# A change to a kernel

A Trainium2 kernel in raw Bass. Each change is traced through the code before it is run; then its result is given, and at the end why.

## The inputs

From the reference program:

~~~python
D_MODEL = 1024
BATCH = 1
SEQ = 256
DEPTH = 2
N_MIXERS = 2
HEAD_DIM = 64
N_HEADS = D_MODEL // HEAD_DIM
N_RWKV = (DEPTH + 1) // 2
N_MOBA = DEPTH // 2
DECAY_LORA = max(32, int(round(1.8 * D_MODEL ** 0.5 / 32)) * 32)
AAA_LORA = max(32, int(round(1.8 * D_MODEL ** 0.5 / 32)) * 32)
GATE_LORA = max(32, int(round(0.6 * D_MODEL ** 0.8 / 32)) * 32)
GN_EPS = HEAD_DIM * 1e-5
MOBA_BLOCK = 256
MOBA_TOPK = 3
Q_CHUNK = 128
ROPE_THETA = 10000.0
D_FF = -(-8 * D_MODEL // (3 * 256)) * 256
ALPHA = (2 * DEPTH) ** 0.25
BETA = (8 * DEPTH) ** -0.25
LN_EPS = 1e-5
DEPTH_2 = 1
N_MEM = 256
D_MIX = D_MODEL
ML_HEADS = 4
ML_DH = D_MIX // 2 // ML_HEADS
ML_W = ML_HEADS * ML_DH
ML_CHUNK = 64
CONV_W = 4
FX_HEADS = 8
FX_DH = (D_MIX - ML_W) // FX_HEADS
FX_W = FX_HEADS * FX_DH
Q_BLOCK = 128
X_HEADS = 4
X_DH = D_MODEL // X_HEADS
D_FF_2 = 4 * D_MODEL
EPS = 1e-6
IN_SIZES = (2 * ML_W, ML_W, ML_W, ML_HEADS, ML_HEADS, FX_W, FX_W, FX_W, FX_HEADS)
def setup_inputs(seed=0):
    out = dict(first_inputs(seed))
    for name, value in second_inputs(seed + 1).items():
        if name != "x":
            out[name + "_2"] = value
    return out
def setup_inputs(seed=0):
    import zlib
    import numpy as np
    out = dict(_drawn_inputs(seed))
    spreads = {}
    factors = {'rwkv_w1': 7.351,
     'rwkv_w2': 7.217,
     'rwkv_a0': 5.047,
     'rwkv_k_k': 7.266,
     'rwkv_k_a': 4.284,
     'rwkv_gn_g': 4.895,
     'rwkv_gn_b': 7.794,
     'ml_conv_b_2': 8.0,
     'ml_b_i_2': 64.0,
     'ml_b_f_2': 31.176,
     'fx_b_f_2': 26.648,
     'ln_x_2': 5.053,
     'ln_mem_2': 3.577}
    for name, (base, spread) in spreads.items():
        noise = np.random.default_rng([zlib.crc32(name.encode()), seed]).standard_normal(out[name].shape)
        drawn = base * np.exp(spread * noise) if base else spread * noise
        out[name] = __import__('jax').numpy.asarray(drawn.astype(out[name].dtype))
    for name, factor in factors.items():
        out[name] = (out[name] * factor).astype(out[name].dtype)
    return out
~~~

## The kernel

This version passes the check below. Parts that the changes do not touch are left out, as marked.

~~~python
from contextlib import ExitStack
import numpy as np
import concourse.bass as bass
from concourse import mybir
F32 = mybir.dt.float32
F32R = mybir.dt.float32r
ALU = mybir.AluOpType
ACT = mybir.ActivationFunctionType
AX_X = mybir.AxisListType.X
P = 128
T = 256
TT = T // P
C = 1024
KT = C // P
HD = 64
NEG = -1.0e30
# ... lines 17 to 29 left out
HB = 64
NL = 6
def constants():
# ... lines 33 to 51 left out
    low = np.where(j <= i, 0.0, NEG)
# ... lines 53 to 56 left out
def weight_plan():
# ... lines 58 to 63 left out
    def tall(src, layer, n):
# ... lines 65 to 110 left out
    at, out = 0, {}
# ... lines 112 to 120 left out
LORA_B = GLORA - P
GB = 3 * LORA_B
RS = 44
def build(nc, d, out, upto=99):
    plan, first = weight_plan()
    n_slabs = len(plan)
    with ExitStack() as ctx:
        def sb(name, shape, dt=F32, where=None):
            return (where or ctx).enter_context(nc.sbuf_tensor(name, shape, dt))
        def sem(name):
            return ctx.enter_context(nc.semaphore(name))
        ps = ctx.enter_context(nc.psum_tensor("ps", [P, 8, 512], F32))
# ... lines 133 to 135 left out
        x_tm = sb("x_tm", [P, TT, C])
        mix_hi = sb("mix_hi", [P, KT, T], F32R)
        mix_lo = sb("mix_lo", [P, KT, T], F32R)
        cols_b, n_b = const_columns("base")
# ... lines 140 to 142 left out
        mv = sb("mv", [P, TT, 2])
        sd = sb("sd", [P, TT])
        rstd = sb("rstd", [P, TT])
# ... lines 146 to 154 stand in the diff
            ar = sb("ar", [P, KT, TT, 2, P], where=a_rw)
            k_fm, r_fm = (ar[:, :, :, n, :].rearrange("p a t c -> p (a t) c") for n in range(2))
            rk_sel = sb("rk_sel", [P, KT, 2], where=a_rw)
            one_less_ka = sb("one_less_ka", [P, KT], where=a_rw)
            v_tm = sb("v_tm", [P, TT, C], where=a_rw)
# ... lines 160 to 213 left out
        x_hi = sb("x_hi", [P, KT, T], F32R, a_m)
        x_lo = sb("x_lo", [P, KT, T], F32R, a_m)
        xn = sb("xn", [P, TT, C], where=a_m)
# ... lines 217 to 228 left out
        with ExitStack() as a:
# ... lines 230 to 233 left out
            ln1_gain, ln1_offset = (sb(n, [P, KT], where=a) for n in ("ln1_gain", "ln1_offset"))
# ... lines 235 to 243 left out
        with ExitStack() as a:
# ... lines 245 to 252 left out
            bias = sb("bias", [P, 4, 3 * P], where=a)
# ... lines 254 to 274 left out
        hi_done, lo_done, slab_done = sem("hi_done"), sem("lo_done"), sem("slab_done")
        dve_step, act_step, pool_step = sem("dve_step"), sem("act_step"), sem("pool_step")
# ... lines 277 to 286 left out
        def slab_hi(i):
            return spare_hi[:, :] if i in SPARE else w_hi[:, slot(i), :]
        def slab_lo(i):
            return spare_lo[:, :] if i in SPARE else w_lo[:, slot(i), :]
# ... lines 291 to 301 left out
        def wview(w, kind):
            return w.rearrange("p (k n) -> p k n", k=8 if kind == "wide" else 2)
# ... lines 304 to 371 left out
        stat_ready, sd_ready, xn_ready, tr_ready, xfm_ready, xhi_ready, xlo_ready, xtm_ready = (
            sem(n) for n in ("stat_ready", "sd_ready", "xn_ready", "tr_ready", "xfm_ready", "xhi_ready",
# ... lines 374 to 386 left out
            sem(n) for n in ("conv_ready", "silu_ready", "gate_mm", "gate_abs", "gate_ln", "gate_rows", "gate_tr",
                             "gate_cols", "em_ready"))
# ... lines 389 to 395 stand in the diff
        mem_loaded, final_ready = sem("mem_loaded"), sem("final_ready")
        NORMS = [
# ... lines 398 to 400 left out
            ("lnx", ("ln_x_2", 0), None, 2, False), ("ln2", ("ln2_2", 0), None, 2, False),
            ("final", None, None, 2, False)]
# ... lines 403 to 412 stand in the diff
            return ps[:, feature_bank(q, k), T * (k % 2):T * (k % 2) + T]
        FFN = {"ffn0": (first["ffn0"], 11, 0, 2, 3), "ffn1": (first["ffn1"], 11, 11, 2, 3), "ff2": (first["ff2"], 16, 22, 6, 2)}
# ... lines 415 to 432 left out
        def tok(t):
            return slice(P * t, P * t + P)
        def pcol(name, n=0):
            return par[:, PCOL[name] + n:PCOL[name] + n + 1]
        def chain(eng, s):
            count = [0]
            def link(ins):
                count[0] += 1
                ins.then_inc(s, 1)
                eng.wait_ge(s, count[0])
# ... lines 443 to 445 left out
        def _(sp):
# ... lines 447 to 469 left out
            for g in range(1, 4):
                if g == 3:
                    sp.wait_ge(chain_ready, chain_at(2, C_Y1) + 1)
                    sp.dma_start(x_tm[:, :, :], d["x"]).then_inc(x_loaded, 16)
# ... lines 474 to 485 left out
            for n, (t, at) in enumerate(((0, slice(0, C)), (1, slice(0, 512)), (1, slice(512, C)))):
                sp.wait_ge(final_ready, n + 1)
                sp.dma_start(out[:, t, at], xn[:, t, at]).then_inc(out_stored, 16)
            sp.wait_ge(out_stored, 48)
        @block.scalar
        def _(act):
            link = chain(act, act_step)
            def hi(i, r=0, per=0):
# ... lines 494 to 496 left out
                if held_before(i) is not None:
                    act.wait_ge(slab_done, held_before(i) + 1 + r * per)
# ... lines 499 to 503 left out
                nc.scalar.copy(slab_hi(i), w_raw[:, i % RAW, :]).then_inc(hi_done, 1)
            def take_proj(i):
                act.wait_ge(slab_done, i + 1)
# ... lines 507 to 562 left out
            act.wait_ge(slab_done, 4)
# ... lines 564 to 580 left out
            def key_scale(g):
# ... lines 582 to 585 left out
                for m in range(2):
                    ins = nc.scalar.activation(kmod[:, 2 * m:2 * m + 2, :], av[:, 4 * g + 2 * m:4 * g + 2 * m + 2, :], ACT.Identity,
                                               scale=pcol("rwkv_k_a", 2 * g + m),
                                               bias=one_less_ka[:, 2 * g + m:2 * g + m + 1])
# ... lines 590 to 600 left out
            def decay(g):
                for m in range(2):
                    ins = nc.scalar.activation(mid_step[:, m:m + 1], mid_plus[:, 2 * m + 1:2 * m + 2], ACT.Identity, scale=-1.0,
                                               bias=mid_plus[:, 2 * m:2 * m + 1])
                link(ins)
                nc.scalar.activation(first_decay[:, :], mid_plus[:, :], ACT.Exp)
                for m in range(2):
                    nc.scalar.activation(sdec[:, g, m:m + 1], cum[:, 2 * m, P - 1:P], ACT.Exp, scale=-DECAY,
                                         bias=mid_step[:, m:m + 1])
# ... lines 610 to 612 left out
            def hi_half(i, q, signal=None):
                act.wait_ge(raw_loaded[i % RAW], 16 * (i // RAW + 1))
                act.wait_ge(slab_done, held_before(i) + 1)
                at = slice(1024 * q, 1024 * q + 1024)
                if i in HALVES:
                    for m in range(2):
                        ins = nc.scalar.copy(halves_placed(slab_hi(i)[:, at], m), halves_first(w_raw[:, i % RAW, at], m))
                else:
                    ins = nc.scalar.copy(slab_hi(i)[:, at], w_raw[:, i % RAW, at])
                if q:
                    ins.then_inc(hi_done, 1)
                elif signal:
                    ins.then_inc(signal, 1)
# ... lines 626 to 655 left out
            def chain_step(g, k):
                z = chain_bank(g, k)
                low, high = slice(0, HB), slice(HB, P)
# ... lines 659 to 771 left out
            def deviation(q, t):
                e = NORMS[q][3]
                act.wait_ge(stat_ready, STATS_BEFORE[q] + t + 1)
                nc.scalar.activation(sd[:, t:t + 1], mv[:, t, 1:2], ACT.Sqrt, bias=eps_c[:, e:e + 1]).then_inc(sd_ready, 1)
            def squares_of_all(q, t, src):
                e = NORMS[q][3]
                link(nc.scalar.activation(xn[:, t, :], src[:, t, :], ACT.Square, accum_out=square[:, t:t + 1]))
                nc.scalar.activation(sd[:, t:t + 1], square[:, t:t + 1], ACT.Sqrt, scale=1.0 / C,
                                     bias=eps_c[:, e:e + 1]).then_inc(sd_ready, 1)
            def squares_of_half(q, n):
                e = NORMS[q][3]
                act.wait_ge(stat_ready, STATS_BEFORE[q] + n + 2)
                at = slice(512 * n, 512 * n + 512)
                link(nc.scalar.activation(xn[:, 1, at], x_tm[:, 1, at], ACT.Square, accum_out=square[:, 1 + n:2 + n]))
                if n:
                    nc.scalar.activation(sd[:, 1:2], square[:, 2:3], ACT.Sqrt, scale=1.0 / C,
                                         bias=square[:, 3:4]).then_inc(sd_ready, 1)
                else:
                    link(nc.scalar.activation(square[:, 3:4], square[:, 1:2], ACT.Identity, scale=1.0 / C,
                                              bias=eps_c[:, e:e + 1]))
            def normalized(q, t, src):
                act.wait_ge(rstd_ready, 2 * q + t + 1)
                at = slice(512, C) if t else slice(0, C)
                if NORMS[q][4]:
                    ins = nc.scalar.activation(xn[:, t, at], src[:, t, at], ACT.Identity, scale=rstd[:, t:t + 1],
# ... lines 797 to 803 stand in the diff
                if q not in BY_PARTS and q != 5:
                    return nc.scalar.activation(x_hi[:, k, :], feature_tile(q, k), ACT.Copy, scale=pcol(g_at[0], g_at[1] + k))
                if q == 4:
                    return nc.scalar.activation(x_fm[:, k, :], feature_tile(q, k), ACT.Identity,
                                                scale=ln1_gain[:, k:k + 1], bias=ln1_offset[:, k:k + 1])
                if b_at:
# ... lines 810 to 815 stand in the diff
                if q not in BY_PARTS:
# ... lines 817 to 846 stand in the diff
                    squares_of_all(q, 0, x_tm)
                    for n in range(2):
                        squares_of_half(q, n)
                    return
                features(q)
                if second:
                    hi_half(second, 1)
                    hi(second + 1)
            def squares_of_residual():
                junk = x_fm[:, :, :].rearrange("p (t a) c -> p t (a c)", t=TT)
                for t in range(TT):
                    act.wait_ge(residual_ready, t + 1)
                    link(nc.scalar.activation(junk[:, t], x_tm[:, t, :], ACT.Square, accum_out=square[:, t:t + 1]))
                    nc.scalar.activation(factor_dev[:, t:t + 1], square[:, t:t + 1], ACT.Sqrt, scale=1.0 / C,
                                         bias=eps_c[:, 2:3]).then_inc(sd_ready, 1)
            def load_gain(which, layer, q):
                if q:
                    act.wait_ge(xtm_ready, 2 * q)
                else:
                    act.wait_ge(slab_done, first["rkv"] + 12)
# ... lines 867 to 870 left out
            def ffn(name):
                s0, n, h0, per, rounds = FFN[name]
                slabs = per * (2 if name == "ff2" else 3)
                def step(j, r=0):
                    up, down = ffn_slabs(name, j)
                    if j < n:
                        act.wait_ge(slab_done, up[0] + 1 + r * slabs)
# ... lines 878 to 888 left out
                        if j >= 2:
                            act.wait_ge(slab_done, ffn_slabs(name, j - 1)[1] + 1 + r * slabs)
# ... lines 891 to 904 left out
            def take(n, i, dst, scale=1.0):
                act.wait_ge(slab_done, i + 1)
# ... lines 907 to 919 left out
            def take_o(o, bank, o_sb, f2, ready=None):
                act.wait_ge(o_ready, ready or o + 1)
# ... lines 922 to 926 left out
                nc.scalar.copy(mix_hi[:, f2, :], z).then_inc(o_taken, 1)
# ... lines 928 to 967 left out
            act.wait_ge(slab_done, first["moba_o"] + 4)
# ... lines 969 to 978 left out
            def take_scaled(name, j, dst, func=ACT.Copy):
                n = P_FIRST[name] + j
                act.wait_ge(slab_done, first[name] + j + 1)
# ... lines 982 to 997 left out
            nc.scalar.activation(za[:, :], za[:, :], ACT.Ln, bias=1.0).then_inc(gate_ln, 1)
# ... lines 999 to 1012 left out
            nc.scalar.activation(conv_out[:, :, :], conv_out[:, :, :], ACT.Silu).then_inc(silu_ready, 1)
            takes("fx_qk", 4, lambda j: (fx_q, fx_k)[j // 2][:, 2 * (j % 2):2 * (j % 2) + 2, :],
# ... lines 1015 to 1021 stand in the diff
            def take_memory(n):
                j = n % 4
                act.wait_ge(slab_done, memory_slab(n) + 1)
# ... lines 1025 to 1030 left out
            for u in range(4):
                act.wait_ge(row_taken, u + 1)
                nc.scalar.activation(bias[:, u, :], bias[:, u, :], ACT.Exp).then_inc(w_ready, 1)
# ... lines 1034 to 1042 left out
            nc.scalar.activation(ml_rs[:, :], ml_rs[:, :], ACT.Sqrt, scale=1.0 / P, bias=eps_c[:, 2:3]).then_inc(ml_sd, 1)
# ... lines 1044 to 1048 left out
            for b in range(2):
                act.wait_ge(ml_fm, b + 1)
                nc.scalar.copy(mix_hi[:, 2 * b:2 * b + 2, :], se_o[:, :, :]).then_inc(o_taken, 1)
# ... lines 1052 to 1096 left out
        def _(pool):
# ... lines 1098 to 1149 left out
            plink(tt(offset, offset, over(gn_b[:, :], TT), ALU.add))
# ... lines 1151 to 1153 left out
            def gain_offset(q, t, n):
                at = slice(512 * n, 512 * n + 512)
                plink(nc.gpsimd.tensor_tensor(x_tm[:, t, at], xn[:, t, at], gain[:, 0, at], ALU.mult))
# ... lines 1157 to 1163 stand in the diff
                    for n in range(2):
                        if q == 1:
                            pool.wait_ge(o_ready, t + 1)
# ... lines 1167 to 1172 stand in the diff
                    pool.wait_ge(p_taken, P_FIRST[name] + j + 1)
                    if name == "ml_qk":
                        part = conv_in[:, 2 * j:2 * j + 2, 3:T + 3]
# ... lines 1176 to 1179 left out
        def _(dve):
# ... lines 1181 to 1186 left out
            def lo(i, r=0, per=0):
# ... lines 1188 to 1196 left out
                V.tensor_tensor(slab_lo(i), w_raw[:, i % RAW, :], slab_hi(i).bitcast(F32),
                                ALU.subtract).then_inc(lo_done, 1)
# ... lines 1199 to 1212 left out
            def mix_low(n, q, dst, high, k=slice(0, KT)):
                dve.wait_ge(mix_hi_done, n + 1 + (k.stop == KT))
                V.tensor_tensor(dst[:, k, :], mixed[:, q % 2, k, :], high[:, k, :].bitcast(F32),
                                ALU.subtract).then_inc(mix_lo_done, 1)
# ... lines 1217 to 1240 left out
            dve.wait_ge(slab_done, 4)
# ... lines 1242 to 1250 left out
            def decays(g):
# ... lines 1252 to 1257 left out
                V.tensor_tensor_scan(flat(cum), rc("reset"), flat(sw[:, k4, :]), 0.0, ALU.mult, ALU.add).then_inc(cum_ready, 1)
# ... lines 1259 to 1280 left out
            def y_variance(g):
                dve.wait_ge(ysq_ready, g + 1)
                V.tensor_reduce(yvar[:, :], y_sq[:, :, :], AX_X, ALU.add).then_inc(yvar_ready, 1)
            def mix_out_low(g, k=S_YT):
                wait_side(dve, side_at(g, k))
                f = slice(0, T) if g < 3 else tok(int(k == S_YU))
                V.tensor_tensor(mix_lo[:, 2 * g:2 * g + 2, f], (y_fm if g < 3 else y_last_fm)[:, :, f], mix_hi[:, 2 * g:2 * g + 2, f].bitcast(F32),
                                ALU.subtract).then_inc(rwkv_lo_done, 1)
            def last_statistics(t):
                at = slice(4 * t, 4 * t + 4)
                y, mean, y2 = y_last[:, at, :], last_mean[:, at], y_last_sq[:, at, :]
# ... lines 1292 to 1295 left out
                V.tensor_reduce(last_var[:, at], y2, AX_X, ALU.add).then_inc(yvar_ready, 1)
# ... lines 1297 to 1307 left out
            def take_scores(g):
# ... lines 1309 to 1314 left out
                for t in range(TT):
                    four = dd[:, t, 0, :, :]
                    V.tensor_tensor(four, four, over(rc("ident_h"), 4), ALU.add).then_inc(near_taken[t], 1)
# ... lines 1318 to 1331 left out
            def take_half_level(g, slot):
                n, dd = slot // 2 + 1, dd_m[g % 2]
                for t in range(TT):
# ... lines 1335 to 1338 left out
                    else:
                        d = by_bank(dd[:, t, 0])
                        V.tensor_tensor(d, level_banks(t, 0), d, ALU.add).then_inc(inv_taken[t], 1)
            def gate_low(g):
                dve.wait_ge(gate_hi_done, g + 1)
                V.tensor_tensor(g2_lo[:, :], g2, g2_hi[:, :].bitcast(F32), ALU.subtract)
                low = g2b_s[2 * LORA_B:GB, :]
                V.tensor_tensor(low, g2b[2 * LORA_B:GB], low.bitcast(F32), ALU.subtract).then_inc(gate_lo_done, 1)
# ... lines 1347 to 1406 left out
            last_outputs(1)
            lo(first["rwkv_o"] + 1 + WS)
# ... lines 1409 to 1419 stand in the diff
                return V.scalar_tensor_tensor(at, at, scale, ps[:, base + 2 * t + n, :], ALU.mult, ALU.add)
            def half_statistics(t, n):
                return V.bn_stats(stats[:, t, n, :], x_tm[:, t, 512 * n:512 * n + 512])
            def mean_variance(t):
                V.bn_aggr(mv[:, t, :], stats[:, t, :, :].rearrange("p a b -> p (a b)")).then_inc(stat_ready, 1)
# ... lines 1425 to 1431 stand in the diff
                ins.then_inc(rstd_ready, 1)
            def normalized(q, t, at, src):
                dve.wait_ge(rstd_ready, 2 * q + t + 1)
                if NORMS[q][4]:
                    ins = V.tensor_scalar(xn[:, t, at], src[:, t, at], mv[:, t, 0:1], rstd[:, t:t + 1],
                                          ALU.subtract, ALU.mult)
                else:
                    ins = V.tensor_scalar(xn[:, t, at], src[:, t, at], rstd[:, t:t + 1], None, ALU.mult)
                ins.then_inc(xn_dve if t else xn0_ready, 1)
            def to_features(q, k):
                name, g_at, b_at, e, mean = NORMS[q]
                dve.wait_ge(tr_ready, KT * FM_NORMS.index(q) + 2 * (k // 2) + 2)
                if q == 4:
                    return V.tensor_scalar(x_fm[:, k, :], feature_tile(q, k), ln1_gain[:, k:k + 1], ln1_offset[:, k:k + 1],
                                           ALU.mult, ALU.add)
                if b_at:
                    return V.tensor_scalar(x_fm[:, k, :], feature_tile(q, k), pcol(g_at[0], g_at[1] + k),
                                           pcol(b_at[0], b_at[1] + k), ALU.mult, ALU.add)
                return V.tensor_scalar(x_fm[:, k, :], feature_tile(q, k), pcol(g_at[0], g_at[1] + k), None, ALU.mult)
            def low_part(q, k, n, ready):
                dve.wait_ge(xhi_ready, KT * FM_NORMS.index(q) + ready)
                V.tensor_tensor(x_lo[:, k:k + n, :], x_fm[:, k:k + n, :], x_hi[:, k:k + n, :].bitcast(F32), ALU.subtract)\
                 .then_inc(xlo_ready, n)
            def features(q, ks=range(KT)):
                if q not in BY_PARTS:
                    g_at = NORMS[q][1]
                    for k in ks:
                        dve.wait_ge(xhi_ready, KT * FM_NORMS.index(q) + 2 * (k // 2) + 2)
# ... lines 1460 to 1491 stand in the diff
                    at = slice(SLAB // 2 * n, SLAB // 2 * n + SLAB // 2)
                    return V.tensor_tensor(slab_lo(second)[:, at], w_raw[:, second % RAW, at],
                                           slab_hi(second)[:, at].bitcast(F32), ALU.subtract)
                add_product(x_tm, 1.0, 0, 0, last_slab, product)
                add_product(x_tm, 1.0, 0, 1, last_slab, product).then_inc(xn0_ready, 1)
                add_product(x_tm, 1.0, 1, 0, last_slab, product).then_inc(xn_dve, 1)
# ... lines 1498 to 1504 stand in the diff
            def last_norm(last_slab, product):
                def result(t, at):
                    dve.wait_ge(rstd_ready, 17 + t)
                    V.scalar_tensor_tensor(xn[:, t, at], x_tm[:, t, at], rstd[:, t:t + 1], gain[:, 0, at],
                                           ALU.mult, ALU.mult).then_inc(final_ready, 1)
                add_product(x_tm, 1.0, 0, 0, last_slab, product)
                add_product(x_tm, 1.0, 0, 1, last_slab, product).then_inc(stat_ready, 1)
                add_product(x_tm, 1.0, 1, 0, last_slab, product).then_inc(stat_ready, 1)
# ... lines 1513 to 1515 left out
                add_product(x_tm, 1.0, 1, 1, last_slab, product).then_inc(stat_ready, 1)
# ... lines 1517 to 1519 left out
            def ffn(name):
                s0, n, h0, per, rounds = FFN[name]
                slabs = per * (2 if name == "ff2" else 3)
                def step(j, r=0):
                    up, down = ffn_slabs(name, j)
                    if j < n:
# ... lines 1526 to 1531 left out
                        dve.wait_ge(slab_done, up[-1] + 1 + r * slabs)
# ... lines 1533 to 1545 left out
                        V.tensor_tensor(hid_lo[:, j % 2, :], hid[:, j % 2, :], hid_hi[:, j % 2, :].bitcast(F32),
                                        ALU.subtract).then_inc(hid_ready, 1)
# ... lines 1548 to 1561 left out
            def masked(u, s, tiles, mask):
# ... lines 1563 to 1570 left out
                if u >= U_X:
                    dve.wait_ge(rstd_ready, 14)
                    V.scalar_tensor_tensor(mx[:, n:n + 2], rs[:, n:n + 2], -1.0, rstd[:, :], ALU.mult, ALU.mult)\
                     .then_inc(masked_ready, 1)
                else:
                    V.tensor_scalar(mx[:, n:n + 2], rs[:, n:n + 2], -1.0, None, ALU.mult).then_inc(masked_ready, 1)
# ... lines 1577 to 1583 left out
            def out_low(o, o_sb, f2):
                dve.wait_ge(o_taken, o + 1)
                o_f = ps[:, 4, :].rearrange("p (a b) -> p a b", a=2) if o == O_MOBA + 3 else o_sb[:, :, :]
                V.tensor_tensor(mix_lo[:, f2, :], o_f, mix_hi[:, f2, :].bitcast(F32), ALU.subtract).then_inc(o_lo_done, 1)
# ... lines 1588 to 1600 left out
            def rope(g, n):
# ... lines 1602 to 1609 left out
                V.tensor_tensor(dst[:, :, :], dst[:, :, :], rt[:, :, :], ALU.add).then_inc(rope_done, 1)
# ... lines 1611 to 1645 left out
            V.tensor_tensor(sel[:, :], ident[:, 0:12], ident[:, 32:RS], ALU.add).then_inc(sel_set, 1)
# ... lines 1647 to 1652 left out
            norm(3, ALPHA, first["ffn1"] + 32, 4)
            def residual(t):
                link(V.tensor_tensor(x_tm[:, t, :], xn[:, t, :], gain[:, 0, :], ALU.mult))
                V.tensor_tensor(x_tm[:, t, :], x_tm[:, t, :], gain[:, 1, :], ALU.add).then_inc(residual_ready, 1)
            dve.wait_ge(gain_loaded, 128)
            after(first["ffn1"] + 31)
# ... lines 1659 to 1665 stand in the diff
            link(V.memset(gst[:, :], 0.0))
            dve.wait_ge(late_loaded, 64)
            after(first["ml_qk"])
            for t in range(TT):
                dve.wait_ge(sd_ready, 8 + t + 1)
                ins = V.reciprocal(factor_col[:, t:t + 1], factor_dev[:, t:t + 1])
                ins.then_inc(rstd_ready, 1)
            dve.wait_ge(rstd_ready, 10)
# ... lines 1674 to 1691 left out
            link(V.tensor_tensor(zf[:, :], zf[:, :], za[:, :], ALU.subtract))
            link(V.tensor_tensor_scan(gst[0:12, :], ones_t[:, :], zf[:, :], 0.0, ALU.mult, ALU.add))
            link(V.tensor_tensor(gi[0:4, :], gi[0:4, :], gst[0:4, :], ALU.subtract))
            V.tensor_tensor_scan(gst[32:36, :], ones_t[0:4, :], gi[0:4, :], 0.0, ALU.mult, ALU.max).then_inc(gate_rows, 1)
            after(first["ml_qk"] + 3)
            dve.wait_ge(row_hi, 1)
# ... lines 1698 to 1704 stand in the diff
            link(ins)
            for n in range(1, 4):
# ... lines 1707 to 1709 left out
                for k in range(KT):
                    ins = V.scalar_tensor_tensor(conv_out[:, k, :], conv_in[:, k, n:n + T], pcol("ml_conv_w_2", KT * n + k),
                                                 conv_out[:, k, :], ALU.mult, ALU.add)
# ... lines 1713 to 1716 left out
            for i in (1, 2):
                to_features(5, 2 * i)
                to_features(5, 2 * i + 1).then_inc(xfm_ready, 1)
# ... lines 1720 to 1780 left out
            V.tensor_reduce(ml_rs[:, :], ml_sq, AX_X, ALU.add).then_inc(ml_var, 1)
# ... lines 1782 to 1841 left out
            dve.wait_ge(rstd_ready, 16)
            last_norm(first["ff2"] + 31, 7)
        @block.tensor
        def _(pe):
            def three(out, hi_l, lo_l, hi_r, lo_r, start, stop):
                nc.tensor.matmul(out, hi_l, hi_r, start=start, stop=False)
                nc.tensor.matmul(out, hi_l, lo_r, start=False, stop=False)
                return nc.tensor.matmul(out, lo_l, hi_r, start=False, stop=stop)
            def wide_fm(i, hi_x, lo_x, bank, r=0, per=0):
                wait_slab(pe, i, r, per)
                wh, wl = wview(slab_hi(i), "wide"), wview(slab_lo(i), "wide")
# ... lines 1853 to 1857 left out
                last.then_inc(slab_done, 1)
            def wide_as_ready(i, hi_x, lo_x, bank, order, x_ready, late=None, half=None):
# ... lines 1860 to 1863 left out
                wh, wl = wview(slab_hi(i), "wide"), wview(slab_lo(i), "wide")
# ... lines 1865 to 1874 left out
                last.then_inc(slab_done, 1)
            def wide_tm(i, hi_x, lo_x, bank):
                wait_slab(pe, i)
                wh, wl = wview(slab_hi(i), "wide"), wview(slab_lo(i), "wide")
# ... lines 1879 to 1883 left out
                last.then_inc(slab_done, 1)
            def tall_unit(i, hi_x, lo_x, start, stop, t, n, base=0):
                wh, wl = wview(slab_hi(i), "tall"), wview(slab_lo(i), "tall")
                for k in range(2):
                    f, c = slice(P * t, P * t + P), slice(512 * n, 512 * n + 512)
                    last = three(ps[:, base + 2 * t + n, :], hi_x[:, k, f], lo_x[:, k, f], wh[:, k, c], wl[:, k, c],
                                 start and k == 0, stop and k == 1)
                if t and n:
# ... lines 1892 to 1897 stand in the diff
                    for n in range(2):
                        tall_unit(i, hi_x, lo_x, start, False, t, n)
# ... lines 1900 to 2103 left out
            def v_part(n):
# ... lines 2105 to 2107 left out
                wh, wl = wview(slab_hi(i), "wide"), wview(slab_lo(i), "wide")
                last = three(ps[:, v_bank(i), T * t:T * t + T], mix_hi[:, k, tok(t)], mix_lo[:, k, tok(t)], wh[:, k, :], wl[:, k, :],
                             k == 0, k == KT - 1)
                if t and k == KT - 1:
                    last.then_inc(slab_done, 1)
# ... lines 2113 to 2156 left out
            def out_unit(i, t, n):
                wait_slab(pe, first["rwkv_o"] + i)
                wh, wl = (wview(z(first["rwkv_o"] + i), "tall") for z in (slab_hi, slab_lo))
# ... lines 2160 to 2163 left out
                if t and n:
                    last.then_inc(slab_done, 1)
                elif i == 3:
                    last.then_inc(bank_done, 1)
# ... lines 2168 to 2195 left out
            def transposed(q, t, ks):
                n, src = FM_NORMS.index(q), x_tm if q in (6, 7) else xn
# ... lines 2198 to 2207 stand in the diff
                        last.then_inc(tr_ready, 1)
            def transposes(q, waits=((0, 0), (0, 0), (0, 0))):
                for t in range(TT):
                    warm(ps[:, waits[t][0], :], waits[t][1])
                    transposed(q, t, range(KT))
                warm(ps[:, waits[2][0], :], waits[2][1])
            def last_two(a, b, hi_a, lo_a, hi_b, lo_b, b_ready, q=None):
                wait_slab(pe, a)
                for n in range(2):
                    tall_unit(a, hi_a, lo_a, False, False, 0, n)
                pe.wait_ge(*b_ready)
                wait_slab(pe, b)
                for n in range(2):
                    tall_unit(b, hi_b, lo_b, False, True, 0, n)
                for n in range(2):
                    tall_unit(a, hi_a, lo_a, False, False, 1, n)
# ... lines 2224 to 2230 stand in the diff
                def step(j, r=0):
                    up, down = ffn_slabs(name, j)
                    if j < n:
                        if h0 + j >= 2:
                            pe.wait_ge(ffn_taken, h0 + j - 1 + r * per)
                        for m, i in enumerate(up):
                            if j == 0 and m == 0:
                                wide_as_ready(i, x_hi, x_lo, 4, k_order(q), xlo_ready, q if q == 7 else None)
# ... lines 2239 to 2256 left out
            def project(n, i, wide, order=None, late=None):
# ... lines 2258 to 2261 left out
                else:
                    wide(i, x_hi, x_lo, n % 3)
            def p_transposes(u, s, kind):
                pe.wait_ge(p_ready, u + 1)
                for n, (c0, tq, tk) in enumerate(BLOCKS[kind]):
                    at = (0 if tk == 0 else (P if kind == "causal" else T)) + P * tq if kind == "full" else P * n
                    last = nc.tensor.transpose(ps[:, 4 + u % 4, at:at + P], s[:, u % 4, c0:c0 + P], ident)
# ... lines 2269 to 2277 stand in the diff
            def moba_scores(g):
                pe.wait_ge(rope_done, 2 * g + 2)
# ... lines 2280 to 2302 left out
            def moba_unit(i, t, n):
                tall_unit(first["moba_o"] + i, mix_hi[:, 2 * i:2 * i + 2, :], mix_lo[:, 2 * i:2 * i + 2, :], i == 0, i == 3, t, n)
# ... lines 2305 to 2307 left out
            for g in range(3):
# ... lines 2309 to 2314 left out
                else:
                    pe.wait_ge(o_lo_done, O_MOBA + 1)
                    pe.wait_ge(p_taken, 12)
                    wait_slab(pe, first["moba_o"])
# ... lines 2319 to 2326 left out
            wait_slab(pe, first["moba_o"] + 1)
# ... lines 2328 to 2332 left out
            wait_slab(pe, first["moba_o"] + 2)
            moba_unit(2, 0, 0)
            moba_unit(2, 0, 1)
            moba_outputs(3)
            moba_unit(2, 1, 0)
            pe.wait_ge(o_lo_done, O_MOBA + 4)
            wait_slab(pe, first["moba_o"] + 3)
            moba_unit(3, 0, 0)
# ... lines 2341 to 2350 stand in the diff
                for k in range(KT):
                    last = three(ps[0:36, 3, 0:T], gate_hi[:, k, :], gate_lo[:, k, :], x_hi[:, k, :], x_lo[:, k, :],
                                 k == 0, k == KT - 1)
# ... lines 2354 to 2578 left out
~~~

## The check

Each version is built for the chip and then run in the instruction-level simulator with its race detector on. The run must end, and the outputs must be finite and agree with the reference within bounds. A version can fail by a data race, a semaphore race, a deadlock, NaN or inf, wrong values, a read of memory that it has not written, or a refusal by the build. The simulator fills memory that was never written with NaN and refuses most reads of bytes that still belong to an earlier tile.

## Change 1, to the kernel above

~~~diff
--- before.py
+++ after.py
@@ -146,9 +146,9 @@
         shift = sb("shift", [P, TT])
         square = sb("square", [P, 4])
         eps_c = sb("eps_c", [P, 3])
-        mx = sb("mx", [P, 8])
-        sm = sb("sm", [P, 8])
-        rs = sb("rs", [P, 8])
+        small = sb("small", [P, 24])
+        mx, sm, rs = (small[:, 8 * n:8 * n + 8] for n in range(3))
+        parts = small[:, 0:18].rearrange("p (a b) -> p a b", b=6)
         ident = base_c[:, 0:P]
         causal = base_c[:, P:4 * P]
         with ExitStack() as a_rw:
@@ -389,7 +389,8 @@
         row_ready, row_taken, w_ready, ml_var, ml_sd, ml_ready, ml_tr, ml_fm = (
             sem(n) for n in ("row_ready", "row_taken", "w_ready", "ml_var", "ml_sd", "ml_ready", "ml_tr", "ml_fm"))
         bank_done = sem("bank_done")
-        rstd_ready, xn0_ready, xn_act, xn_dve = sem("rstd_ready"), sem("xn0_ready"), sem("xn_act"), sem("xn_dve")
+        rstd_ready, xn0_ready, xn_first, xn_dve, xn_rest = (
+            sem(n) for n in ("rstd_ready", "xn0_ready", "xn_first", "xn_dve", "xn_rest"))
         residual_ready, factor_spread, factor_tr, factor_set, factored = (
             sem(n) for n in ("residual_ready", "factor_spread", "factor_tr", "factor_set", "factored"))
         zero_set, half_hi = sem("zero_set"), sem("half_hi")
@@ -403,10 +404,8 @@
         FM_NORMS = [0, 1, 2, 4, 5, 6, 7]
         STATS_BEFORE = {0: 0, 1: 2, 2: 4, 3: 6, 8: 8}
         BY_PARTS = (0, 1, 2, 4)
-        PARTS_ORDER = [(0, 1), (1, 2), (2, 4), (3, 4), (6, 6), (7, 6), (4, 8), (5, 8)]
-        IN_ORDER = [(k, k + 1) for k in range(KT)]
         def k_order(q):
-            return [(k, KT * FM_NORMS.index(q) + n) for k, n in (PARTS_ORDER if q in BY_PARTS else IN_ORDER)]
+            return [(k, KT * FM_NORMS.index(q) + k + 1) for k in range(KT)]
         def feature_bank(q, k):
             return (6, 7, 0, 1)[k // 2] if q in (0, 2, 7) else 4 + k // 2
         def feature_tile(q, k):
@@ -797,7 +796,7 @@
                                                bias=shift[:, t:t + 1])
                 else:
                     ins = nc.scalar.activation(xn[:, t, at], src[:, t, at], ACT.Copy, scale=rstd[:, t:t + 1])
-                ins.then_inc(xn_act if t else xn0_ready, 1)
+                ins.then_inc(xn_rest if t else xn0_ready, 1)
             def to_features(q, k):
                 name, g_at, b_at, e, mean = NORMS[q]
                 act.wait_ge(tr_ready, KT * FM_NORMS.index(q) + 2 * (k // 2) + 2)
@@ -810,6 +809,12 @@
                     return nc.scalar.activation(x_fm[:, k, :], feature_tile(q, k), ACT.Identity,
                                                 scale=pcol(g_at[0], g_at[1] + k), bias=pcol(b_at[0], b_at[1] + k))
                 return nc.scalar.activation(x_fm[:, k, :], feature_tile(q, k), ACT.Copy, scale=pcol(g_at[0], g_at[1] + k))
+            def high_from_bank(q, k):
+                name, g_at, b_at, e, mean = NORMS[q]
+                act.wait_ge(tr_ready, KT * FM_NORMS.index(q) + 2 * (k // 2) + 2)
+                scale, bias = ((ln1_gain[:, k:k + 1], ln1_offset[:, k:k + 1]) if q == 4 else
+                               (pcol(g_at[0], g_at[1] + k), pcol(b_at[0], b_at[1] + k)))
+                nc.scalar.activation(x_hi[:, k, :], feature_tile(q, k), ACT.Identity, scale=scale, bias=bias).then_inc(xhi_ready, 1)
             def high_part(k, n):
                 nc.scalar.copy(x_hi[:, k:k + n, :], x_fm[:, k:k + n, :]).then_inc(xhi_ready, n)
             def features(q):
@@ -817,30 +822,23 @@
                     for k in range(KT):
                         to_features(q, k).then_inc(xhi_ready, 1)
                     return
-                for k in range(2):
-                    link(to_features(q, k))
-                    high_part(k, 1)
-                act.wait_ge(xfm_ready, 2 * FM_NORMS.index(q) + 1)
-                high_part(2, 2)
-                to_features(q, 6)
-                link(to_features(q, 7))
-                high_part(6, 2)
-                act.wait_ge(xfm_ready, 2 * FM_NORMS.index(q) + 2)
-                high_part(4, 2)
+                for k in range(0, KT, 2):
+                    high_from_bank(q, k)
+                    link(to_features(q, k + 1))
+                    high_part(k + 1, 1)
             def late_squares(q):
                 e, n = NORMS[q][3], FM_NORMS.index(q)
                 for t in range(TT):
-                    act.wait_ge(xn_act if t else xn0_ready, n + 1)
+                    act.wait_ge(xn_rest if t else xn0_ready, n + 1)
                     link(nc.scalar.activation(xn[:, t, :], x_tm[:, t, :], ACT.Square, accum_out=square[:, t:t + 1]))
                     nc.scalar.activation(sd[:, t:t + 1], square[:, t:t + 1], ACT.Identity if q == 7 else ACT.Sqrt,
                                          scale=1.0 / C, bias=eps_c[:, e:e + 1]).then_inc(sd_ready, 1)
             def norm(q, second=None):
                 if NORMS[q][4]:
-                    for t in range(TT):
-                        deviation(q, t)
-                        normalized(q, t, x_tm)
-                        if t == 0:
-                            hi_half(second, 0)
+                    deviation(q, 0)
+                    normalized(q, 0, x_tm)
+                    hi_half(second, 0)
+                    deviation(q, 1)
                     q = 4 if q == 3 else q
                 else:
                     act.wait_ge(stat_ready, STATS_BEFORE[q] + 1)
@@ -1015,7 +1013,7 @@
                   lambda j: (HD ** -0.5, 1.0)[j // 2])
             take_scaled("fx_v", 0, fx_v)
             act.wait_ge(slab_done, first["fx_v"] + 2)
-            act.wait_ge(xfm_ready, 2 * FM_NORMS.index(5) + 2)
+            act.wait_ge(xfm_ready, 2)
             for i in range(4):
                 high_part(2 * i, 2)
             take_scaled("fx_v", 1, fx_v)
@@ -1157,7 +1155,12 @@
                 ins = nc.gpsimd.tensor_tensor(x_tm[:, t, at], x_tm[:, t, at], gain[:, 1, at], ALU.add)
                 if n:
                     ins.then_inc(xtm_ready, 1)
+            def normalized_rest(q):
+                pool.wait_ge(rstd_ready, 2 * q + 2)
+                nc.gpsimd.tensor_scalar(xn[:, 1, 512:C], x_tm[:, 1, 512:C], mv[:, 1, 0:1], rstd[:, 1:2], ALU.subtract, ALU.mult)\
+                  .then_inc(xn_rest, 1)
             for q in range(3):
+                normalized_rest(q)
                 pool.wait_ge(xlo_ready, KT * FM_NORMS.index(q) + KT)
                 pool.wait_ge(gain_loaded, 32 * (q + 1))
                 for t in range(TT):
@@ -1167,6 +1170,7 @@
                         else:
                             pool.wait_ge(hid_ready, (0, 0, 11)[q] + 2 * t + n + 1)
                         gain_offset(q, t, n)
+            normalized_rest(3)
             pool.wait_ge(factor_set, 1)
             for name, n in (("ml_qk", 4), ("fx_qk", 4)):
                 for j in range(n):
@@ -1409,11 +1413,20 @@
             mix_out_low(3, S_YU)
             def after(i, r=0, per=0):
                 lo(refill(i), r, per)
+            def banks_before(product):
+                return 0 if product == 1 else 3 + 4 * (product - 2)
+            def add_quarter(scale, m, last_slab, product):
+                if m:
+                    dve.wait_ge(slab_done, last_slab + 1)
+                else:
+                    dve.wait_ge(bank_done, banks_before(product) + 4)
+                at = x_tm[:, 1, 512 + 256 * m:768 + 256 * m]
+                return V.scalar_tensor_tensor(at, at, scale, ps[:, 3, 256 * m:256 * m + 256], ALU.mult, ALU.add)
             def add_product(src, scale, t, n, last_slab, product, base=0):
                 if t and n:
                     dve.wait_ge(slab_done, last_slab + 1)
                 else:
-                    dve.wait_ge(bank_done, 3 * (product - 1) + 2 * t + n + 1)
+                    dve.wait_ge(bank_done, banks_before(product) + 2 * t + n + 1)
                 at = src[:, t, 512 * n:512 * n + 512]
                 if product == 7:
                     return V.scalar_tensor_tensor(at, ps[:, base + 2 * t + n, :], rstd[:, t:t + 1], at, ALU.mult, ALU.add)
@@ -1425,7 +1438,7 @@
             def scales(q, t):
                 dve.wait_ge(sd_ready, 2 * q + t + 1)
                 ins = V.reciprocal(rstd[:, t:t + 1], sd[:, t:t + 1])
-                if NORMS[q][4]:
+                if NORMS[q][4] and t == 0:
                     link(ins)
                     ins = V.scalar_tensor_tensor(shift[:, t:t + 1], mv[:, t, 0:1], -1.0, rstd[:, t:t + 1],
                                                  ALU.mult, ALU.mult)
@@ -1460,32 +1473,40 @@
                         V.scalar_tensor_tensor(x_lo[:, k, :], feature_tile(q, k), pcol(g_at[0], g_at[1] + k),
                                                x_hi[:, k, :].bitcast(F32), ALU.mult, ALU.subtract).then_inc(xlo_ready, 1)
                     return
-                to_features(q, 2)
-                low_part(q, 0, 1, 1)
-                to_features(q, 3).then_inc(xfm_ready, 1)
-                low_part(q, 1, 1, 2)
-                low_part(q, 2, 2, 4)
-                to_features(q, 4)
-                to_features(q, 5).then_inc(xfm_ready, 1)
-                low_part(q, 6, 2, 6)
-                low_part(q, 4, 2, 8)
-            def first_half_sums(scale, last_slab, product, base=0):
+                for k in range(0, KT, 2):
+                    link(to_features(q, k))
+                    low_part(q, k, 1, k + 1)
+                    low_part(q, k + 1, 1, k + 2)
+            def norm(q, scale, last_slab, product):
+                base = 0 if q else 2
                 add_product(x_tm, scale, 0, 0, last_slab, product, base)
                 link(add_product(x_tm, scale, 0, 1, last_slab, product, base))
                 half_statistics(0, 0)
                 link(half_statistics(0, 1))
                 mean_variance(0)
-                link(add_product(x_tm, scale, 1, 0, last_slab, product, base))
-                half_statistics(1, 0)
-            def norm(q, scale, last_slab, product):
-                base = 0 if q else 2
-                first_half_sums(scale, last_slab, product, base)
-                scales(q, 0)
-                link(add_product(x_tm, scale, 1, 1, last_slab, product, base))
-                link(half_statistics(1, 1))
-                mean_variance(1)
+                if q == 2:
+                    scales(q, 0)
+                    link(add_product(x_tm, scale, 1, 0, last_slab, product, base))
+                else:
+                    add_product(x_tm, scale, 1, 0, last_slab, product, base)
+                    scales(q, 0)
+                    dve.wait_ge(rstd_ready, 2 * q + 1)
+                V.bn_stats(parts[:, 0, :], x_tm[:, 1, 0:512])
+                if q:
+                    for m in range(2):
+                        link(add_quarter(scale, m, last_slab, product))
+                        ins = V.bn_stats(parts[:, 1 + m, :], x_tm[:, 1, 512 + 256 * m:768 + 256 * m])
+                else:
+                    link(add_product(x_tm, scale, 1, 1, last_slab, product, base))
+                    ins = V.bn_stats(parts[:, 1, :], x_tm[:, 1, 512:1024])
+                link(ins)
+                V.bn_aggr(mv[:, 1, :], small[:, 0:18 if q else 12]).then_inc(stat_ready, 1)
                 scales(q, 1)
-                normalized(q, 1, slice(0, 512), x_tm)
+                dve.wait_ge(rstd_ready, 2 * q + 2)
+                for n, ready in enumerate((xn_first, xn_dve)):
+                    at = slice(256 * n, 256 * n + 256)
+                    V.tensor_scalar(xn[:, 1, at], x_tm[:, 1, at], mv[:, 1, 0:1], rstd[:, 1:2], ALU.subtract, ALU.mult)\
+                     .then_inc(ready, 1)
                 features(4 if q == 3 else q)
             def sums_and_features(q, last_slab, product, second):
                 def second_low(n):
@@ -1498,7 +1519,7 @@
                 dve.wait_ge(half_hi, q - 5)
                 second_low(0)
                 features(q, range(2))
-                add_product(x_tm, 1.0, 1, 1, last_slab, product).then_inc(xn_act, 1)
+                add_product(x_tm, 1.0, 1, 1, last_slab, product).then_inc(xn_rest, 1)
                 features(q, range(2, KT))
                 dve.wait_ge(hi_done, second + 1)
                 second_low(1).then_inc(lo_done, 1)
@@ -1659,7 +1680,7 @@
             dve.wait_ge(xn0_ready, FM_NORMS.index(4) + 1)
             residual(0)
             after(first["ffn1"] + 32)
-            dve.wait_ge(xn_act, FM_NORMS.index(4) + 1)
+            dve.wait_ge(xn_rest, FM_NORMS.index(4) + 1)
             residual(1)
             V.memset(conv_in[:, :, 0:3], 0.0)
             V.memset(ones_t[:, :], 1.0)
@@ -1698,7 +1719,7 @@
             V.scalar_tensor_tensor(gst_s[32:RS], gst[0:12, :], -1.0, gst_s[0:12].bitcast(F32), ALU.mult, ALU.subtract)
             V.tensor_tensor(gi_s[32:36], gi[0:4, :], gi_s[0:4].bitcast(F32), ALU.subtract).then_inc(row_lo, 1)
             dve.wait_ge(factored, 4)
-            dve.wait_ge(xn_act, FM_NORMS.index(5) + 1)
+            dve.wait_ge(xn_rest, FM_NORMS.index(5) + 1)
             for k in range(KT):
                 ins = V.tensor_scalar(conv_out[:, k, :], conv_in[:, k, 0:T], pcol("ml_conv_w_2", k), pcol("ml_conv_b_2", k),
                                       ALU.mult, ALU.add)
@@ -1892,6 +1913,14 @@
                     last.then_inc(slab_done, 1)
                 elif stop:
                     last.then_inc(bank_done, 1)
+            def last_unit(i, hi_x, lo_x):
+                wh, wl = wview(slab_hi(i), "tall"), wview(slab_lo(i), "tall")
+                for m, done in enumerate((bank_done, slab_done)):
+                    for k in range(2):
+                        c = slice(512 + 256 * m, 768 + 256 * m)
+                        last = three(ps[:, 3, 256 * m:256 * m + 256], hi_x[:, k, tok(1)], lo_x[:, k, tok(1)], wh[:, k, c], wl[:, k, c],
+                                     False, k == 1)
+                    last.then_inc(done, 1)
             def tall(i, hi_x, lo_x, start, r=0, per=0):
                 wait_slab(pe, i, r, per)
                 for t in range(TT):
@@ -2198,10 +2227,12 @@
                 for k in ks:
                     if t == 0 and k == 0:
                         pe.wait_ge(xn0_ready, n + 1)
-                    if t and k == 0:
+                    if t and k == 0 and q in BY_PARTS:
+                        pe.wait_ge(xn_first, BY_PARTS.index(q) + 1)
+                    if t and k == (2 if q in BY_PARTS else 0):
                         pe.wait_ge(xn_dve, n + 1)
                     if t and k == 4:
-                        pe.wait_ge(xn_act, n + 1)
+                        pe.wait_ge(xn_rest, n + 1)
                     at = T * (k % 2) + P * t
                     last = nc.tensor.transpose(ps[:, feature_bank(q, k), at:at + P], src[:, t, P * k:P * k + P], ident)
                     if t:
@@ -2224,7 +2255,10 @@
                     if q and n:
                         transposed(q, 0, range(KT))
                         transposed(q, 1, range(4))
-                    tall_unit(b, hi_b, lo_b, False, True, 1, n)
+                    if n:
+                        last_unit(b, hi_b, lo_b)
+                    else:
+                        tall_unit(b, hi_b, lo_b, False, True, 1, n)
             def ffn(name, q):
                 s0, n, h0, per, rounds = FFN[name]
                 slabs = per * (2 if name == "ff2" else 3)
@@ -2269,9 +2303,9 @@
                 last.then_inc(pt_ready, 1)
             pe.wait_ge(rwkv_lo_done, 1)
             pe.wait_ge(chain_taken, chain_at(3, C_Y1) + 1)
-            transposes(0, ((0, 11), (3, 4), (0, 0)))
+            transposes(0, ((0, 6), (3, 5), (0, 0)))
             ffn("ffn0", 0)
-            transposes(1, ((0, 0), (1, 7), (1, 4)))
+            transposes(1, ((0, 0), (1, 7), (0, 0)))
             def moba_project(g, n):
                 i = 3 * g + n
                 project(i, first["qkv"] + i, wide_tm if n == 2 else wide_fm, None if i else k_order(1))
@@ -2341,10 +2375,10 @@
             moba_unit(3, 0, 1)
             moba_unit(2, 1, 1)
             moba_unit(3, 1, 0)
-            moba_unit(3, 1, 1)
-            transposes(2, ((5, 7), (5, 4), (5, 2)))
+            last_unit(first["moba_o"] + 3, mix_hi[:, 6:8, :], mix_lo[:, 6:8, :])
+            transposes(2, ((5, 0), (5, 7), (5, 0)))
             ffn("ffn1", 2)
-            transposes(4, ((0, 0), (1, 7), (1, 4)))
+            transposes(4, ((0, 0), (1, 7), (0, 0)))
             def gates():
                 pe.wait_ge(xlo_ready, KT * FM_NORMS.index(4) + KT)
                 pe.wait_ge(gate_w_lo, 1)
~~~

### Trace

1. Hunks in order.
 - `mx`, `sm`, `rs` become slices of `small` [P,24]; `parts` views its columns 0:18.
 - `xn_act` becomes `xn_rest`; `xn_first` is new. `PARTS_ORDER` goes, so `k_order` counts in k order.
 - ACT: t=1 signals `xn_rest`; `high_from_bank` is new; `features` is regrouped; `norm` keeps only `deviation(q, 1)` for t=1; the `xfm_ready` wait becomes 2.
 - Pool: `normalized_rest` writes `xn[:, 1, 512:C]`.
 - DVE: `banks_before`, `add_quarter`, statistics in parts, `xn[:, 1, 0:512]` in two pieces, even features only.
 - PE: `last_unit` splits the last bank-3 product into column halves; waits in `transposed`; warm counts.

2. `small`. Does `parts` overwrite live `mx`, `sm` or `rs`? Columns 0:18 cover `mx`, `sm` and two columns of `rs`. `norm(2)` follows `moba_o`, whose products consume the softmax results, so writing starts after a `bank_done` that follows the MoBA work. The later `masked` code writes `mx` on DVE after `norm(3)`. Within the printed lines nothing live is destroyed.

3. `xn_first`, `xn_dve`, `xn_rest`. Each of norms 0, 1, 2, 3 increments `xn_first` once, and PE waits for `BY_PARTS.index(q) + 1` = 1, 2, 3, 4. `xn_dve` also gets one per norm, matching n+1. For t=1, k=0 and 1 read columns 0:256, k=2 and 3 read 256:512, k=4 starts at 512; the waits at k=0, 2 and 4 cover exactly these.

4. `xn_rest` has Pool, then ACT, then DVE as incrementers. Can they mix? Pool's fourth increment is what PE needs before the q=4 transposes, and ACT's features of q=4 wait on `tr_ready`. ACT's fifth therefore comes after it.

5. Pool's new instruction. `pool.wait_ge(rstd_ready, 2 * q + 2)` gives 2, 4, 6, 8. `rstd_ready` for t=1 is now incremented by the reciprocal itself, since the shift is limited to `t == 0`. All operands are SBUF, so the ban on PSUM for GpSimd is kept. The later `gain_offset` read of `xn` waits for `xlo_ready`, which follows the transposes that waited on `xn_rest`. `residual(1)` waits for `xn_rest` 4 before it rewrites `x_tm[:, 1]`. Ordered.

6. `bank_done` totals. Product 1 gives 3. Product 2 (`ffn0`) goes through `last_two`: (0,0), (0,1), (1,0) and the first half of `last_unit`, so 4, reaching 7. MoBA: three `moba_unit(3, ...)` increments plus `last_unit`, reaching 11. `ffn1` reaches 15. `banks_before(2)` = 3, (3) = 7, (5) = 15. `add_quarter(m=0)` for product 2 waits for 7, which is the increment after columns 0:256. Some of the later products' call lines are left out.

7. `xfm_ready`: the BY_PARTS norms gave 2 each, 8 in all, and the old wait was 2·4+2 = 10. With those removed only q=5 gives 2, and the wait is 2. Consistent.

8. Statistics. For q≥1, `parts` holds pieces of 512, 256 and 256 columns, 18 values. `bn_aggr` must weight by each piece's count; the Trainium skill does not say how it does. For q=0, 12 values of two equal pieces, as before. `link(ins)` precedes the aggregate, and the `rstd_ready` wait separates `add_product(1,0)` from its `bn_stats` when q is not 2.

9. Features by parts. DVE links `to_features(q, k)` for even k, then waits for `xhi_ready` k+1 and k+2. ACT increments in order 1 to 8: `high_from_bank` for even k, then `link(to_features)` and `high_part` for odd k. Each `x_lo` subtraction has both operands finished, and since it uses the actual `x_hi`, rounding does not matter. Whether q=0, 1 and 2 all have `b_at` stands in left-out lines.

10. Bank use in features. `feature_bank(q, k)` is one bank per pair of k. For q=1, k=0, ACT's `high_from_bank` and DVE's `to_features` both wait for `tr_ready` 8+2 = 10 and then both read bank 4, all partitions. ACT continues with k=1 in that same bank. Does anything hold one engine back? DVE's first `xhi_ready` wait stands after its bank read; ACT has no wait on DVE. Nothing orders them. The old split gave ACT pairs 0/1 and 6/7, DVE pairs 2/3 and 4/5, so different banks. The non-parts branch still waits for `2 * (k // 2) + 2`, both ACT reads of the bank, before DVE touches it. The Trainium skill's PSUM page counts ScalarE-read with VectorE-read on one bank and quadrant as a collision, same bytes or not.

11. Bank use in `last_unit`. The loop writes `ps[:, 3, 0:256]` with six matmuls, increments `bank_done`, then at once writes `ps[:, 3, 256:512]` with six more before `slab_done`. For product 2, DVE's `add_quarter(scale, 0, ...)` starts at `bank_done` 7 and reads `ps[:, 3, 0:256]`. Does a line hold PE until that read is over? No `pe.wait_ge` stands between m=0 and m=1, and DVE waits for `slab_done` only for m=1. So PE writes bank 3 in all four quadrants while DVE may read bank 3. The bytes are disjoint, so values are not mixed by addressing. The Trainium skill's PSUM page says disjoint columns of one bank still collide and that protection goes by bank and quadrant, not by address. The old code read bank 3 only after `slab_done`. This recurs for products 3 and 4.

12. Accumulation in `last_unit`: `start` is False throughout and the bank's earlier unit opened all 512 columns, so the halves add correctly.

13. Warm-ups. `transposes(0, ...)` warms banks 0 and 3; DVE's bank-3 read at base 2 precedes `xn0_ready`, which PE awaited at t=0. For q=1 bank 1 is likewise already read; for q=2 bank 5 is outside 0 to 3. These close.

14. Ranking. Semaphore totals, `xn` pieces and Pool ordering hold, so deadlock and wrong values look unlikely. The exposed faults are two unordered bank sharings: ACT and DVE reading one feature bank from `norm(0)` on, then PE writing bank 3 beside DVE's `add_quarter` read at product 2. The second is a write against a read with no ordering line. The check names bank conflicts among data races; the remaining doubt is whether its detector works by whole banks or by bytes. The forecast is a data race on a PSUM bank.

Verdict before the run: it fails with a data race (chance of passing: 40 in 100).

### Result

The version failed with a data race.

~~~text
PsumBankConflict: PSUM bank conflict (core 0): Activation READ(ps) and the earlier DVE READ(ps) both use PSUM bank 6, partitions 0-31, and nothing orders them: the earlier instruction is DVE instruction #332 and engine Activation is only synchronized with DVE instructions through #330.
Prior Instruction I-2788 : DVE TensorScalarPtr wait:S[tr_ready]>=2 out=[dt.float32@x_fm_set:[[2048, 128], [1, 256]]] in=[dt.float32@ps_set+3072:[[4096, 128], [1, 256]], dt.float32@par_set+88:[[228, 128], [1, 1]], dt.float32@par_set+104:[[228, 128], [1, 1]]] op0=AluOpType.mult reverse0=False op1=AluOpType.add reverse1=False apply_transpose=False is_tensor_scalar_addr=False is_scalar_tensor_tensor=False is_tensor_tensor_scan=False negate_second_output=False  update:S[dve_step]++1
Current Instruction I-774 : ACT Activation wait:S[tr_ready]>=2 out=[dt.float32r@x_hi_set:[[2048, 128], [1, 256]]] in=[dt.float32@ps_set+3072:[[4096, 128], [1, 256]], dt.float32@par_set+104:[[228, 128], [1, 1]], dt.float32@par_set+88:[[228, 128], [1, 1]], 0] func=ActivationFunctionType.Identity  update:S[xhi_ready]++1
~~~

## Trying a fix

Step 10 found this pair: DVE's `to_features(q, k)` and ACT's `high_from_bank` read bank 6 (`ps_set+3072`) at q=0, k=0, both after `tr_ready` 2. DVE must wait for `xhi_ready` k+2, past ACT's reads of both tiles. Step 11's bank 3 overlap needs `add_quarter` to wait for `slab_done`.

~~~diff
--- before.py
+++ after.py
@@ -1417,8 +1417,5 @@
                 return 0 if product == 1 else 3 + 4 * (product - 2)
             def add_quarter(scale, m, last_slab, product):
-                if m:
-                    dve.wait_ge(slab_done, last_slab + 1)
-                else:
-                    dve.wait_ge(bank_done, banks_before(product) + 4)
+                dve.wait_ge(slab_done, last_slab + 1)
                 at = x_tm[:, 1, 512 + 256 * m:768 + 256 * m]
                 return V.scalar_tensor_tensor(at, at, scale, ps[:, 3, 256 * m:256 * m + 256], ALU.mult, ALU.add)
@@ -1475,4 +1472,5 @@
                     return
                 for k in range(0, KT, 2):
+                    dve.wait_ge(xhi_ready, KT * FM_NORMS.index(q) + k + 2)
                     link(to_features(q, k))
                     low_part(q, k, 1, k + 1)
~~~

ACT's `high_part(k + 1, 1)` follows both of its reads of the pair's bank, so `xhi_ready` k+2 orders DVE behind them, and ACT's loop waits on nothing from DVE. Both quarters are now read after PE's last write to bank 3. The `bank_done` totals stay as they were, with the fourth increment unawaited. The remaining risk is a hidden race in left-out lines, over the reuse of `small` or the new Pool work, or a count of the later products. Chance of passing: 77 in 100.

The patched version stopped with an error in the simulator.

~~~text
RuntimeError: I-7846: start=False matmul into ps outside an open accumulation group in that PSUM bank (none started, already stopped, or the data belongs to another group): missing start=True?
~~~

### A second try, on top of the first

The bank 6 conflict no longer stops the run; the accumulation fault it hid now shows. The message names a `start=False` matmul in a bank with no open group. It gives no bank, but `last_unit` has that shape. An earlier unit opens bank 3 once over 512 columns. At m=0, k=1 the argument `k == 1` makes the last of `three`'s matmuls carry `stop=True`, which closes the bank's group. The six matmuls of m=1 follow with `start=False`. Step 12 judged only the start flags. A repair has to stop once, on the last matmul of m=1. Setting `start=True` at m=1 would discard the earlier slabs' sums there. `tall_unit` covers its bank in one piece, so it needs no change.

~~~diff
--- before.py
+++ after.py
@@ -1918,5 +1918,5 @@
                         c = slice(512 + 256 * m, 768 + 256 * m)
                         last = three(ps[:, 3, 256 * m:256 * m + 256], hi_x[:, k, tok(1)], lo_x[:, k, tok(1)], wh[:, k, c], wl[:, k, c],
-                                     False, k == 1)
+                                     False, m == 1 and k == 1)
                     last.then_inc(done, 1)
             def tall(i, hi_x, lo_x, start, r=0, per=0):
~~~

The group now stays open from the first slab's unit to the final matmul of m=1, and `add_quarter` reads only after `slab_done`, which that matmul raises, so nothing reads an open group. The arithmetic and the semaphore totals are unchanged. What remains is a fault later in the run, in a left-out line: a wait on `bank_done` for products 5 to 7, the reuse of `small` after MoBA, or the Pool write of `xn`. Chance of passing: 77 in 100.

The patched version passed the check.

The run passed, so neither the bank 6 conflict nor the closed group remains; no run tested `add_quarter`'s `slab_done` wait alone, and the patched version was not run on a chip. The faults are cured. Given up are `add_quarter`'s early read and, within a feature bank, DVE's read beside ACT's. The first forecast put the remaining risk in left-out lines or a later count, but the next fault was in the printed `last_unit`. The second forecast puts the Pool write of `xn` among left-out lines, but `normalized_rest` is printed.

## Why change 1 failed

The deciding rule is in both the message and the Trainium skill's PSUM page: two engines on one bank and quadrant must be ordered, even read against read. Before the change, in the norms of `BY_PARTS`, ACT took k = 0, 1, 6, 7 and DVE k = 2 to 5, so there they never shared a feature bank.

The second message gives another rule: in the simulator a matmul without a start, issued as those of `last_unit` are, must fall inside an open accumulation group in its bank. Before the change `tall_unit` stopped bank 3 once, after all its columns.

A chip would likely be harmed by the first fault: that page measured ScalarE-read with VectorE-read raising `PSUM_COLLISION`, with wrong data. By the same page `last_mm` has no observable effect, so the early stop alone would not change the sums there. This kernel on a chip: not run.

The trace in hindsight. The forecast was right, and step 10 decided it. It worked q = 1, bank 4; the message shows q = 0, as step 14's "from `norm(0)` on" allowed. Step 14 also says that the check names bank conflicts among data races, but the check as printed speaks only of a data race; it is the message that shows its detector covers them.

Recounted: `bank_done` 3, 7, 11, 15; old `xfm_ready` wait 10; `tr_ready` 10 at q = 1.

Step 12 looked at `start` and not at `stop`, and so missed the fault that the second run showed: the m = 0 half closed the group before m = 1 had been written.

Step 11's fault, PE writing bank 3 columns 256:512 beside `add_quarter`'s read of 0:256, is real by the skill page but was not run to a message: the patched version reads both quarters after `slab_done`. The first message shows that the checker objects to two reads of one bank, here of the same bytes; disjoint columns stay untested. Steps 6 and 9 left unprinted call lines and `b_at` open; the patched version passed with both as they are.

To carry over. When a change re-divides or moves PSUM accesses among TensorE, ScalarE and VectorE, map each engine's accesses to banks and require a semaphore order wherever two engines touch one bank and quadrant, reads included. When it splits an accumulating matmul by columns and the later pieces go on without a start, stop the bank's group only on the last piece.
